# A change to a kernel

A Trainium2 kernel in raw Bass. Each change is traced through the code before it is run; then its result is given, and at the end why.

## The inputs

From the reference program:

~~~python
D_MODEL = 1024
BATCH = 1
SEQ = 256
DEPTH = 2
DEC_BATCH = 1
DEC_SEQ = 64
PAST_LEN = 512
CHUNK = 64
POOL_WINDOWS = (2, 4, 8, 16)
N_POOL_GROUPS = len(POOL_WINDOWS)
POOL_GW = D_MODEL // N_POOL_GROUPS
POOL_BUF = max(POOL_WINDOWS) - 1
WINDOW = 128
N_BACK = WINDOW // CHUNK
HEAD_DIM = 64
N_HEADS = D_MODEL // HEAD_DIM
N_KV_HEADS = 4
GROUP = N_HEADS // N_KV_HEADS
D_FF = 7 * D_MODEL // 2
N_EXPERTS = 8
TOP_K = 2
PLE_DIM = 256
EPS = 1e-6
N_A = DEPTH // 2
N_B = DEPTH - N_A
N_DENSE = (DEPTH + 1) // 2
N_MOE = DEPTH // 2
NEG = -1e30
kernel_name = 'yoco_pool_swa_sink_stream_step'
_drawn_inputs = setup_inputs
def setup_inputs(seed: int = 0) -> dict:
    key = jax.random.key(seed)
    ks = iter(jax.random.split(key, 40))
    f32 = jnp.float32
    def nrm(shape, scale=1.0):
        return jax.random.normal(next(ks), shape, f32) * scale
    kv_buf = _kv_buf_len()
    kvw = N_KV_HEADS * HEAD_DIM
    qw = N_HEADS * HEAD_DIM
    return {
        'x_prompt': nrm((BATCH, SEQ, D_MODEL)),
        'x_sample': nrm((DEC_BATCH, DEC_SEQ, D_MODEL)),
        'state_pool': nrm((N_A, DEC_BATCH, POOL_BUF, D_MODEL)),
        'cache_k': nrm((DEC_BATCH, kv_buf, N_KV_HEADS, HEAD_DIM)),
        'cache_v': nrm((DEC_BATCH, kv_buf, N_KV_HEADS, HEAD_DIM)),
        'p_prompt': nrm((DEPTH, BATCH, SEQ, PLE_DIM)),
        'p_sample': nrm((DEPTH, DEC_BATCH, DEC_SEQ, PLE_DIM)),
        'g_mix': 1.0 + nrm((DEPTH, D_MODEL), 0.05),
        'g_ffn': 1.0 + nrm((DEPTH, D_MODEL), 0.05),
        'g_ple': 1.0 + nrm((DEPTH, D_MODEL), 0.05),
        'g_kv': 1.0 + nrm((D_MODEL,), 0.05),
        'g_final': 1.0 + nrm((D_MODEL,), 0.05),
        'w_pool': nrm((N_A, N_POOL_GROUPS, POOL_GW, POOL_GW), POOL_GW ** -0.5),
        'pool_scale': 1.0 + nrm((N_A, D_MODEL), 0.1),
        'w_q': nrm((N_B, D_MODEL, qw), D_MODEL ** -0.5),
        'b_q': nrm((N_B, qw), 0.02),
        'w_k': nrm((D_MODEL, kvw), D_MODEL ** -0.5),
        'b_k': nrm((kvw,), 0.02),
        'w_v': nrm((D_MODEL, kvw), D_MODEL ** -0.5),
        'b_v': nrm((kvw,), 0.02),
        'w_o': nrm((N_B, qw, D_MODEL), qw ** -0.5),
        'sinks': nrm((N_B, N_HEADS), 0.5),
        'w1_dense': nrm((N_DENSE, D_MODEL, D_FF), D_MODEL ** -0.5),
        'w3_dense': nrm((N_DENSE, D_MODEL, D_FF), D_MODEL ** -0.5),
        'w2_dense': nrm((N_DENSE, D_FF, D_MODEL), D_FF ** -0.5),
        'w_router': nrm((N_MOE, D_MODEL, N_EXPERTS), D_MODEL ** -0.5),
        'b_router': nrm((N_MOE, N_EXPERTS), 0.01),
        'w1_moe': nrm((N_MOE, N_EXPERTS, D_MODEL, D_FF), D_MODEL ** -0.5),
        'w3_moe': nrm((N_MOE, N_EXPERTS, D_MODEL, D_FF), D_MODEL ** -0.5),
        'w2_moe': nrm((N_MOE, N_EXPERTS, D_FF, D_MODEL), D_FF ** -0.5),
        'w_ple_proj': nrm((DEPTH, PLE_DIM, D_MODEL), PLE_DIM ** -0.5),
        'w_ple_gate': nrm((DEPTH, D_MODEL, D_MODEL), D_MODEL ** -0.5),
    }
def setup_inputs(seed=0):
    import zlib
    import numpy as np
    out = dict(_drawn_inputs(seed))
    spreads = {}
    factors = {'g_ple': 2.957, 'b_q': 8.0, 'b_k': 3.053, 'sinks': 34.518, 'b_router': 4.858, 'b_v': 2.674}
    for name, (base, spread) in spreads.items():
        noise = np.random.default_rng([zlib.crc32(name.encode()), seed]).standard_normal(out[name].shape)
        drawn = base * np.exp(spread * noise) if base else spread * noise
        out[name] = __import__('jax').numpy.asarray(drawn.astype(out[name].dtype))
    for name, factor in factors.items():
        out[name] = (out[name] * factor).astype(out[name].dtype)
    return out
~~~

## The kernel

This version passes the check below. Parts that the changes do not touch are left out, as marked.

~~~python
import concourse.bass as bass
from concourse import mybir
from contextlib import ExitStack
F32 = mybir.dt.float32
F32R = mybir.dt.float32r
BF16 = mybir.dt.bfloat16
I32 = mybir.dt.int32
U32 = mybir.dt.uint32
ALU = mybir.AluOpType
ACT = mybir.ActivationFunctionType
AX = mybir.AxisListType
P = 128
D, TP, TS = 1024, 256, 64
T = TP + TS
KC = D // P
FF = 3584
FC = FF // P
NE = 8
# ... lines 19 to 26 left out
UNIT, NRAW, NSPL = 2048, 6, 3
# ... lines 28 to 38 left out
NBK = 7
SEQ = [("g", 0), ("u", 0)]
for _b in range(1, NBK):
    SEQ += [("g", _b), ("u", _b), ("d", _b - 1)]
SEQ += [("d", NBK - 1)]
NU = 2 * len(SEQ)
POS = {s: 2 * n for n, s in enumerate(SEQ)}
QBANK = (4, 6, 4, 6)
# ... lines 47 to 53 stand in the diff
NBACK = NU - 20
assert NU % NRAW == 0 and NU % NSPL == 0 and NRAW % NSPL == 0
RND = NU // NRAW
def build(nc, A):
    ctx = ExitStack()
    with ctx:
        def sb(name, shape, dt=F32):
            return ctx.enter_context(nc.sbuf_tensor("s_" + name, shape, dt))
        def sem(name):
            return ctx.enter_context(nc.semaphore(name))
        PS = ctx.enter_context(nc.psum_tensor("PS", [P, 8, 512], F32))
        raw = sb("raw", [P, NRAW, UNIT])
        Sh, Sl = sb("Sh", [P, NSPL, UNIT], F32R), sb("Sl", [P, NSPL, UNIT], F32R)
# ... lines 67 to 70 left out
        hT = sb("hT", [P, KC, T])
# ... lines 72 to 74 left out
        std = sb("std", [P, T])
        rstd = sb("rstd", [P, T])
        spare = sb("spare", [P, 16])
        eps = sb("eps", [P, 1])
        ones = sb("ones", [P, P])
        ident = sb("ident", [P, P])
        tri = sb("tri", [P, P])
# ... lines 82 to 88 stand in the diff
        trib = sb("trib", [P, P], BF16)
        valid = sb("valid", [P, 3, NE])
        sinks = sb("sinks", [P, 40])
        st = sb("st", [P, 50])
        lg = sb("lg", [P, 3, NE])
        top = sb("top", [P, 3, NE])
        topi = sb("topi", [P, 3, NE], U32)
        rt = sb("rt", [P, 3, 4])
# ... lines 97 to 106 left out
        sn, gs = sb("sn", [P, 2]), sb("gs", [P, 1])
        ix, ixn, ixs = sb("ix", [P, 1], U32), sb("ixn", [P, 1], U32), sb("ixs", [P, 1], U32)
# ... lines 109 to 122 left out
        tail, head = view(G, 7 * D + 8 * BAND, 4 * TS, 4), view(G, 7 * D + 8 * BAND + 4 * TS, 16)
# ... lines 124 to 132 left out
        def squared(k):
            return sq3 if k < 5 else hT
        NKEY = TP + 128 + TS
# ... lines 136 to 151 left out
        x_loaded = [sem("x_loaded0"), sem("x_loaded1")]
        rows_loaded = [sem(f"rows_loaded{t}") for t in range(3)]
        g_loaded, ssq_ready, std3_ready, hrows_ready = sem("g_loaded"), sem("ssq_ready"), sem("std3_ready"), sem("hrows_ready")
        built, inv_ready, head_ready, bands, band_done = sem("built"), sem("inv_ready"), sem("head_ready"), sem("bands"), sem("band_done")
        vec_loaded, small_loaded, hist_loaded, p_loaded, cache_loaded = (sem(n) for n in (
            "vec_loaded", "small_loaded", "hist_loaded", "p_loaded", "cache_loaded"))
        raw_loaded = [sem(f"raw_loaded{s}") for s in range(NRAW)]
        pool_stored, kv_stored, y_stored = sem("pool_stored"), sem("kv_stored"), sem("y_stored")
        hi_ready, lo_ready, unit_done = sem("hi_ready"), sem("lo_ready"), sem("unit_done")
        slots_freed = sem("slots_freed")
        half_done, part_done, kv_left = sem("half_done"), sem("part_done"), sem("kv_left")
        consts, chain = sem("consts"), sem("chain")
        sq_ready, stat_done, std_ready, x_ready = sem("sq_ready"), sem("stat_done"), sem("std_ready"), sem("x_ready")
        sum_ready, sgr_ready, gm_ready, gsc_ready, kvs_ready, qs_ready = (sem(n) for n in ("sum_ready", "sgr_ready", "gm_ready", "gsc_ready", "kvs_ready", "qs_ready"))
        h_ready, hh_ready, hl_ready = sem("h_ready"), sem("hh_ready"), sem("hl_ready")
        ph_ready, pl_ready = sem("ph_ready"), sem("pl_ready")
        silu_done, gu_ready, gh_ready, gl_ready = sem("silu_done"), sem("gu_ready"), sem("gh_ready"), sem("gl_ready")
        eple_ready, sig_ready = sem("eple_ready"), sem("sig_ready")
        k_ready, vT_ready, vt_done, v_ready, q_ready = (sem(n) for n in ("k_ready", "vT_ready", "vt_done", "v_ready", "q_ready"))
# ... lines 171 to 176 stand in the diff
        ixs_ready, ixn_ready, empty_ready = sem("ixs_ready"), sem("ixn_ready"), sem("empty_ready")
        rows_stored, xrow_loaded, ix_ready, sn_ready, fetch_begun = sem("rows_stored"), sem("xrow_loaded"), sem("ix_ready"), sem("sn_ready"), sem("fetch_begun")
        msilu_done, gum_ready, t_done, th_ready, tl_ready = (sem(n) for n in ("msilu_done", "gum_ready", "t_done", "th_ready", "tl_ready"))
        P_ready, gath_done, xh_ready, xl_ready, slots_done, gs_ready = (sem(n) for n in (
            "P_ready", "gath_done", "xh_ready", "xl_ready", "slots_done", "gs_ready"))
        y_ready, y_summed, y_back, yT_done, y_added, stepped = (sem(n) for n in (
            "y_ready", "y_summed", "y_back", "yT_done", "y_added", "stepped"))
        number_ready, number_done, number_taken = sem("number_ready"), sem("number_done"), sem("number_taken")
        rs_ready, yfirst_ready, ysecond_ready = sem("rs_ready"), sem("yfirst_ready"), sem("ysecond_ready")
        PT_ready, yh_ready, yl_ready, scat_done, gate_ready, gpart_ready = (sem(n) for n in (
# ... lines 187 to 189 left out
        def _(sp):
# ... lines 191 to 200 left out
            def expert(e, n, r=0):
                load(Q_MOE + n, A["w_moe"][bass.ds(e * NU + n, 1)].rearrange("a p n -> p (a n)"), r)
            for t in range(3):
                r = TS if t == 2 else P
# ... lines 205 to 215 left out
            sp.dma_start(br[:, :], A["br"]).then_inc(small_loaded, 16)
            sp.dma_start(sinks[:, :], A["sinks"]).then_inc(small_loaded, 16)
            sp.dma_start(wr[:, :, :], A["w_router"].rearrange("(k p) n -> p k n", p=P)).then_inc(small_loaded, 16)
# ... lines 219 to 243 left out
            for t in range(3):
                r = TS if t == 2 else P
# ... lines 246 to 250 left out
            with sp.Fori(0, m * NE + (NE - 1)) as i:
                for n in range(NRAW, NU):
                    expert(i % NE, n, i * RND)
                for n in range(NRAW):
                    load(Q_MOE + NU + n, A["w_moe"][bass.ds(((i + 1) % NE) * NU + n, 1)].rearrange("a p n -> p (a n)"), i * RND)
            last = m * (NE * RND) + (NE - 1) * RND
            for n in range(NRAW, NU):
                expert(NE - 1, n, last)
                if n == NBACK - 4:
                    sp.wait_ge(y_summed, m * (16 * NE) + (64 + 16 * (NE - 1)))
                    for t in range(3):
                        r = TS if t == 2 else P
                        sp.dma_start(yback[0:r, t, :], y_dram[P * t:P * t + r, :]).then_inc(y_back, 16)
            for n in range(4):
                load(Q_MOE + NU + n, A["w_trunk"][Q_MOE + n], last)
            for t in range(3):
                r = TS if t == 2 else P
# ... lines 268 to 275 left out
        def _(pool):
            pool.memset(ones[:, :], 1.0).then_inc(consts, 1)
            pool.memset(eps[:, :], EPS).then_inc(consts, 1)
            pool.iota(iota_i[:, :], pattern=[[1, 16]], base=1, channel_multiplier=0).then_inc(consts, 1)
            pool.dma_start(hrows[TS:TS + HIST, 2, :], A["hist"]).then_inc(hist_loaded, 16)
# ... lines 281 to 285 left out
            pool.wait_ge(consts, 3)
            pool.affine_select(out=ident[:, :], in_=ones[:, :], compare_op=ALU.is_equal, fill=0.0, base=0,
                               pattern=[[-1, P]], channel_multiplier=1).then_inc(consts, 1)
# ... lines 289 to 300 left out
            pool.iota(iota[:, :], pattern=[[1, T]], base=0, channel_multiplier=0,
                      allow_small_or_imprecise_dtypes=True).then_inc(consts, 1)
            pool.iota(slot[:, :], pattern=[[0, 1]], base=0, channel_multiplier=1,
                      allow_small_or_imprecise_dtypes=True).then_inc(consts, 1)
            pool.iota(tg[:, :, 0], pattern=[[0, 3]], base=0, channel_multiplier=1,
                      allow_small_or_imprecise_dtypes=True).then_inc(consts, 1)
            pool.iota(tg[:, :, 1], pattern=[[P, 3]], base=-T, channel_multiplier=0,
                      allow_small_or_imprecise_dtypes=True).then_inc(consts, 1)
            pool.wait_ge(consts, 4)
            pool.affine_select(out=tri[:, :], in_=ones[:, :], compare_op=ALU.is_gt, fill=0.0, base=0,
                               pattern=[[1, P]], channel_multiplier=-1).then_inc(consts, 1)
            pool.memset(valid[:, :, :], 1.0).then_inc(consts, 1)
            pool.memset(onesb[:, :], 1.0).then_inc(consts, 1)
            pool.wait_ge(consts, 11)
            pool.tensor_copy(trib[:, :], tri[:, :]).then_inc(consts, 1)
            pool.wait_ge(consts, 12)
            pool.memset(valid[TS:P, 2, :], 0.0).then_inc(consts, 1)
            pool.wait_ge(consts, 13)
            pool.memset(lg[:, :, :], 0.0).then_inc(consts, 1)
            pool.wait_ge(hrows_ready, 3)
            pool.dma_start(A["pool_prompt"], hrows[P - HIST:P, 1, :]).then_inc(pool_stored, 16)
            pool.dma_start(A["pool_sample"], hrows[TS - HIST:TS, 2, :]).then_inc(pool_stored, 16)
            pool.wait_ge(unit_done, Q_PROJ + 1)
            pool.memset(xrow, 0.0).then_inc(consts, 1)
            pool.wait_ge(consts, NCONST + 2)
# ... lines 326 to 329 left out
            def gather_rows(count):
                pool.wait_ge(ix_ready, count)
                pool.sem_inc(fetch_begun, 1)
                pool.indirect_dma_start(xrow, None, rows_dram, bass.IndirectOffsetOnAxis(ix[:, 0:1], 0)).then_inc(xrow_loaded, 16)
# ... lines 334 to 346 left out
            with pool.Fori(0, m * NE + (NE - 1)) as i:
# ... lines 348 to 352 left out
                pool.indirect_dma_start(y_dram, bass.IndirectOffsetOnAxis(ixs[:, 0:1], 0), yrow, None,
                                        compute_op=ALU.add).then_inc(y_summed, 16)
        @block.scalar
        def _(act):
# ... lines 357 to 360 left out
            def hi(q, r=0):
# ... lines 362 to 364 left out
                for o in (0, UNIT // 2):
                    nc.scalar.activation(Sh[:, q % NSPL, o:o + UNIT // 2], raw[:, q % NRAW, o:o + UNIT // 2], ACT.Copy).then_inc(hi_ready, 1)
            tables = [0]
            def table(f):
                tables[0] += 1
                nc.scalar.activation(spare[:, tables[0]:tables[0] + 1], eps[:, :], f)
# ... lines 371 to 374 left out
            def root(k):
                act.wait_ge(stat_done, k + 1)
                nc.scalar.activation(std[:, :], PS[:, STATB[k], 0:T], ACT.Sqrt, bias=eps[:, :], scale=1.0 / D).then_inc(std_ready, 1)
            def root_columns(k):
                act.wait_ge(stat_done, k + 1)
                nc.scalar.activation(stdc[:, 0:2], PS[:, STATB[k], 0:2], ACT.Sqrt, bias=eps[:, :], scale=1.0 / D)
                nc.scalar.activation(stdc[0:TS, 2:3], PS[0:TS, STATB[k], 2:3], ACT.Sqrt, bias=eps[0:TS, :], scale=1.0 / D).then_inc(std_ready, 1)
            def weighted(g, k, c0, c1):
                out = hT if k == 4 else xw
                for c in range(c0, c1):
                    act.wait_ge(x_ready, KC * (k - 1) + c + 1)
                    nc.scalar.activation(out[:, c, :], xT[:, c, :], ACT.Copy, scale=vec[:, g, c:c + 1]).then_inc(h_ready, 1)
            def high_g(s, g, k, c0=0, c1=KC):
                for c in range(c0, c1):
                    act.wait_ge(x_ready, KC * (k - 1) + (c | (k == 1)) + 1)
                    nc.scalar.activation(operand(Ah, s, c), xT[:, c, :], ACT.Copy, scale=vec[:, g, c:c + 1]).then_inc(hh_ready, 1)
            act.wait_ge(consts, 2)
# ... lines 392 to 399 left out
            for c in range(KC):
                act.wait_ge(band_done, c + 1)
                nc.scalar.activation(Ah3[:, c, :], PS[:, c, 0:T], ACT.Copy).then_inc(hh_ready, 1)
# ... lines 403 to 413 left out
            def high_gu(d, src):
                o = GUOFF[d]
                nc.scalar.activation(view(Ah, o, 2 * T), src, ACT.Copy).then_inc(gh_ready, 1)
# ... lines 417 to 444 left out
            nc.scalar.activation(view(Ah, PA[0], 2 * T), pT[:, :], ACT.Copy).then_inc(ph_ready, 1)
            def embedding(layer, q, n):
# ... lines 447 to 451 left out
                nc.scalar.activation(ep3s[layer][:, c, :], PS[:, EBANK[n] if layer else c, 0:T], ACT.Copy).then_inc(eple_ready, 1)
            def gate_phase(layer, k, s, g, q, r, ahead):
# ... lines 454 to 460 left out
                table(ACT.Sqrt)
# ... lines 462 to 475 left out
                if layer:
# ... lines 477 to 479 left out
                    table(ACT.Sqrt)
                    root_columns(k + 1)
                    act.wait_ge(rs_ready, 2)
                    for t in range(3):
                        r = TS if t == 2 else P
                        act.wait_ge(hrow_done, 7 + t)
                        nc.scalar.activation(yrows[0:r, t, 0:512], PS[0:r, t, :], ACT.Copy, scale=rsc[0:r, t:t + 1]).then_inc(yfirst_ready, 1)
# ... lines 487 to 490 left out
            table(ACT.Sqrt)
# ... lines 492 to 503 left out
            for a in range(2):
                nc.scalar.activation(kTt[:, a, 0:TP], hT[:, a, 0:TP], ACT.Identity, bias=vec[:, B_K, a:a + 1])
                nc.scalar.activation(kTt[:, a, TP + 128:NKEY], hT[:, a, TP:T], ACT.Identity,
                                     bias=vec[:, B_K, a:a + 1]).then_inc(k_ready, 1)
            act.wait_ge(kvs_ready, 2)
            for a in range(2):
                nc.scalar.activation(vT[:, a, :], hT[:, 2 + a, :], ACT.Identity, bias=vec[:, B_V, a:a + 1]).then_inc(vT_ready, 1)
            hi(Q_V + 3)
            act.wait_ge(p_loaded, 32)
            nc.scalar.activation(view(Ah, PA[1], 2 * T), pT[:, :], ACT.Copy).then_inc(ph_ready, 1)
            def query(u):
                act.wait_ge(qs_ready, u + 1)
                for c in (2 * u, 2 * u + 1):
                    nc.scalar.activation(qT[:, c, :], hT[:, 4 + 2 * (u % 2) + c % 2, :], ACT.Identity, bias=vec[:, B_Q, c:c + 1]).then_inc(q_ready, 1)
                if u < 3:
                    hi(Q_Q + u + 3)
            def exps(j):
# ... lines 521 to 525 left out
                for h in range(2):
                    nc.scalar.activation(pp[:, b0 + h, 0:256], PS[:, b0 + h, 0:256], ACT.Exp, scale=0.125,
                                         bias=neg[:, h:h + 1], accum_out=acc[:, h:h + 1])
                    nc.scalar.activation(pp[:, b0 + h, 256:384], PS[:, b0 + h, 256:384], ACT.Exp, scale=0.125,
                                         bias=neg[:, 2 + h:3 + h], accum_out=acc[:, 2 + h:3 + h])
                nc.scalar.activation(psm[:, j % 2, 0:192].rearrange("p (b n) -> p b n", b=2), PS[:, b0:b0 + 2, 384:480], ACT.Exp,
                                     scale=0.125, bias=neg[:, 4:5], accum_out=acc[:, 4:5])
                nc.scalar.activation(st[:, o + 20:o + 25], st[:, o + 10:o + 15], ACT.Exp).then_inc(exp_done, 1)
            def high_o(j):
                act.wait_ge(pv_done, j + 1)
                nc.scalar.activation(Ah3[:, j, :], PS[:, PVBANK[j % 2], 0:T], ACT.Copy).then_inc(oh_ready, 1)
            table(ACT.Exp)
# ... lines 538 to 543 left out
            for j in range(KC):
                if 1 <= j < KC - 1:
                    exps(j + 1)
                for n in range(2):
                    act.wait_ge(pT_done, 2 * j + n + 1)
                    nc.scalar.activation(pTr[:, 2 * (j % 2) + n, :], PS[:, 5 + n, :], ACT.Copy).then_inc(pT_ready, 1)
                if j:
                    high_o(j - 1)
            high_o(KC - 1)
            hi(Q_O + 2)
            table(ACT.Sqrt)
            hi(Q_O + 3)
            for u in range(4):
                for c in (2 * u, 2 * u + 1):
                    squares(4, c, c + 1)
# ... lines 559 to 566 stand in the diff
                r = TS if t == 2 else P
# ... lines 568 to 576 stand in the diff
                nc.scalar.activation(view(Ah, 512 * hf, 512), PS[:, 1 + 3 * hf, :], ACT.Copy).then_inc(xh_ready, 1)
            hi(Q_O + 6)
            for n in range(KC):
                embedding(1, Q_EMB, n)
            high_x(0, 1)
            high_x(1, 2)
            hi(Q_O + 7)
            act.wait_ge(routed, 1)
            m = act.value_load(extra[0:1, 0:1], min_val=0, max_val=2)
            def turn(at, last):
                def high_t(b):
                    act.wait_ge(t_done, at(NBK) + (b + 1))
                    nc.scalar.activation(view(Ah, 1024 + 512 * (b % 2), 512), PS[:, 0, :], ACT.Copy).then_inc(th_ready, 1)
                for n in range(NU):
                    kind, b = SEQ[n // 2]
                    if n % 2 and kind == "g":
                        act.wait_ge(unit_done, at(NU) + (Q_MOE + n + 1))
# ... lines 594 to 596 left out
                    if n == NU - 4:
# ... lines 598 to 601 left out
                    if n == NU - 1:
                        act.wait_ge(unit_done, at(NU) + (Q_MOE + NU))
# ... lines 604 to 606 left out
                        for hf in range(2):
                            if last:
                                nc.scalar.activation(view(ysh, 512 * hf, 512), PS[:, 6 + hf, :], ACT.Copy, scale=gs[:, 0:1]).then_inc(yh_ready, 1)
                            else:
                                nc.scalar.activation(yrow[:, 512 * hf:512 * hf + 512], PS[:, 6 + hf, :], ACT.Copy,
# ... lines 612 to 617 left out
            gate_phase(1, 5, 5, G_PLE1, Q_MOE + NU - 1, end, False)
        @block.tensor
        def _(pe):
            def mm(out, w, m, start, stop, **kw):
                return nc.tensor.matmul(out, w, m, start=start, stop=stop, **kw)
            def mm3(out, wh, wl, xh, xl, start, stop, **kw):
                mm(out, wh, xh, start, False, **kw)
                mm(out, wh, xl, False, False, **kw)
                return mm(out, wl, xh, False, stop, **kw)
# ... lines 627 to 635 left out
            def norm(k):
                pe.wait_ge(sum_ready, k)
                mm(PS[:, STATB[k], 0:T], ones[:, :], squared(k)[:, 0, :], True, True).then_inc(stat_done, 1)
            def norm_columns(k):
                pe.wait_ge(sum_ready, k)
                for t in range(3):
                    r = TS if t == 2 else P
                    last = mm(PS[0:r, STATB[k], t:t + 1], squared(k)[:, 0, P * t:P * t + r], ones[:, 0:1], True, True)
                last.then_inc(stat_done, 1)
            def banded(t, c):
                g, r = c // 2, TS + HIST if t == 2 else P
                o, n, w = ((0, BAND, first), (P, P, steady), (TP, TS, tail))[t]
                return mm(PS[:, c, o:o + n], hrows[0:r, t, P * c:P * c + P], w[0:r, g, 0:n], t == 0, t == 2, skip_group_check=True)
# ... lines 649 to 673 left out
            pe.wait_ge(consts, NCONST)
# ... lines 675 to 761 left out
            def gate_phase(layer, k, s, q, r):
# ... lines 763 to 776 left out
                if layer:
                    def turned(t, c, bank):
                        r = TS if t == 2 else P
                        return nc.tensor.transpose(PS[0:r, bank, P * (c % 4):P * (c % 4) + P], xw[:, c, P * t:P * t + r], ident[:, :])
                    pe.wait_ge(h_ready, KC + 4)
# ... lines 782 to 785 left out
                    pe.wait_ge(h_ready, KC + 7)
# ... lines 787 to 790 left out
                    norm_columns(k + 1)
                    pe.wait_ge(h_ready, KC + 8)
# ... lines 793 to 799 left out
            def scores(j):
                a, b0 = j // 4, 2 * (j % 2)
                def part(b, half, c0, cols, q0, keys):
                    o = 64 * b
                    return mm(PS[64 * half:64 * half + 64, b0 + b, c0:c0 + cols], qT[o:o + 64, j, q0:q0 + 64],
                              kTt[o:o + 64, a, keys:keys + cols], True, True, skip_group_check=True)
                def sample(b, half):
                    o = 64 * b
                    return mm(PS[o:o + 64, b0 + half, 384:480], qT[o:o + 64, j, TP:T],
                              kTt[o:o + 64, a, TP + 96 * half:TP + 96 * half + 96], True, True, skip_group_check=True)
# ... lines 810 to 823 left out
            for u in range(4):
# ... lines 825 to 838 left out
                if u == 1:
                    pe.wait_ge(vT_ready, 2)
                    for t in range(3):
                        n = TS if t == 2 else P
                        for a in range(2):
                            o = 256 * (t % 2) + P * a
                            last = nc.tensor.transpose(PS[0:n, t // 2, o:o + P], vT[:, a, P * t:P * t + n], ident[:, :])
                    last.then_inc(vt_done, 1)
            def transposed(j):
                for n in range(2):
# ... lines 849 to 853 left out
                    for blk in range(4):
                        src = psm[:, j % 2, P * n:P * n + P] if blk == 3 else pp[:, 2 * (j % 2) + n, P * blk:P * blk + P]
                        last = nc.tensor.transpose(PS[:, 5 + n, P * blk:P * blk + P], src, ident[:, :])
                    last.then_inc(pT_done, 1)
            def outputs(j):
# ... lines 859 to 862 left out
                for step in range(5):
                    for b in range(2):
                        o, h, bank = 64 * b, 2 * (j % 2) + b, PVBANK[j % 2]
                        vc = slice(64 * (2 * a + b), 64 * (2 * a + b) + 64)
                        if step < 2:
                            mm(PS[o:o + 64, bank, P:2 * P], vv[:, step, vc], pTr[:, h, P * step:P * step + P], step == 0, step == 1, skip_group_check=True)
                        elif step == 2:
                            mm(PS[o:o + 64, bank, 0:P], vv[:, 0, vc], pTr[:, h, 2 * P:3 * P], True, True, skip_group_check=True)
                        elif step == 3:
                            mm(PS[o:o + 64, bank, TP:T], vv[:, 3, vc], pTr[:, 2 * (j % 2), 384 + o:384 + o + 64], True, False, skip_group_check=True)
                        else:
                            last = mm(PS[o:o + 64, bank, TP:T], vv[0:64, 2, vc], pTr[0:64, 2 * (j % 2) + 1, 384 + o:384 + o + 64], False, True, skip_group_check=True)
# ... lines 875 to 880 left out
                transposed(j)
                if j:
                    outputs(j - 1)
            outputs(KC - 1)
            def rows(half):
                for t in range(3):
                    r = TS if t == 2 else P
# ... lines 888 to 915 stand in the diff
                for i in range(min(t, 2) + 1):
                    w = trib if i == t else onesb
                    last = mm(PS[:, 1, 8 * t:8 * t + 8], w[:, :], sel[:, i, :], i == 0, i == min(t, 2))
            last.then_inc(pos_done, 1)
            def gather(count):
                pe.wait_ge(xrow_loaded, count * 16)
                for hf in range(2):
                    for c in range(4):
                        last = nc.tensor.transpose(PS[:, 1 + 3 * hf, P * c:P * c + P], xrow[:, 512 * hf + P * c:512 * hf + P * c + P], ident[:, :])
                    last.then_inc(gath_done, 1)
            def slot_info():
                for t in range(3):
                    last = mm(PS[:, 1, 0:5], Pm[:, t, :], tg[:, t, :], t == 0, t == 2)
# ... lines 929 to 931 left out
            for t in range(3):
                last = mm(PS[:, 1, 0:2], Pm[:, t, :], tg[:, t, 0:2], t == 0, t == 2)
            last.then_inc(number_done, 1)
# ... lines 935 to 943 left out
            def turn(at, last):
# ... lines 945 to 956 left out
                def transposes(b):
                    pe.wait_ge(gum_ready, at(NBK) + (b + 2))
                    pe.wait_ge(tl_ready, at(NBK) + (b + 1))
                    for q in range(4):
                        done = nc.tensor.transpose(PS[:, 0, P * q:P * q + P], gum[:, b % 2, P * q:P * q + P], ident[:, :])
                    done.then_inc(t_done, 1)
                def down(b, h):
# ... lines 964 to 968 left out
                    for f in range(2):
                        if POS["d", b] + h == NU - 4 and f == 1:
# ... lines 971 to 976 left out
                def earlier(c):
# ... lines 978 to 981 left out
                    for t in range(3):
                        r = TS if t == 2 else P
                        done = nc.tensor.transpose(PS[:, 1, P * t:P * t + r], yback[0:r, t, P * c:P * c + P], ident[0:r, 0:r])
                    done.then_inc(yT_done, 1)
                for kind, b in SEQ:
                    if kind == "u" and b:
                        transposes(b - 1)
                    if POS[kind, b] == NU - 4 and not last:
# ... lines 990 to 1008 left out
            for c in range(KC):
# ... lines 1010 to 1012 left out
                mm(PS[:, c, 0:T], ysh[:, o], PT[:, :], True, False)
                mm(PS[:, c, 0:T], ysl[:, o], PT[:, :], False, True).then_inc(scat_done, 1)
            gate_phase(1, 5, 5, Q_MOE + NU - 1, end)
        @block.vector
        def _(v):
# ... lines 1018 to 1022 left out
            def lo(q, r=0):
                for half in range(2):
                    v.wait_ge(hi_ready, r * (2 * NRAW) + (2 * q + half + 1))
                    o = half * (UNIT // 2)
                    last = nc.vector.tensor_tensor(Sl[:, q % NSPL, o:o + UNIT // 2], raw[:, q % NRAW, o:o + UNIT // 2],
                                                   Sh[:, q % NSPL, o:o + UNIT // 2].bitcast(F32), ALU.subtract)
# ... lines 1029 to 1031 left out
            def norm(k):
                v.wait_ge(std_ready, k + 1)
                link(nc.vector.reciprocal(rstd[:, :], std[:, :]))
# ... lines 1035 to 1038 left out
            def tree(k):
                v.wait_ge(sq_ready, KC * k + KC)
                q3 = squared(k)
                for n in (4, 2):
                    link(nc.vector.tensor_tensor(q3[:, 0:n, :], q3[:, 0:n, :], q3[:, n:2 * n, :], ALU.add))
                nc.vector.tensor_tensor(q3[:, 0, :], q3[:, 0, :], q3[:, 1, :], ALU.add).then_inc(sum_ready, 1)
            def added(k, c):
                v.wait_ge(sq_ready, KC * k + c + 1)
                ins = nc.vector.tensor_tensor(squared(k)[:, 0, :], squared(k)[:, 0, :], squared(k)[:, c, :], ALU.add)
# ... lines 1048 to 1054 left out
            v.wait_ge(consts, 3)
# ... lines 1056 to 1058 left out
            link(nc.vector.tensor_tensor(head, head, ident[:, 0:16], ALU.subtract))
            def band(g, w):
# ... lines 1061 to 1063 left out
                nc.vector.tensor_copy(tail[0:TS, g, :], steady[0:TS, g, 0:TS])
                nc.vector.tensor_copy(tail[TS:TS + HIST, g, :], steady[TS:TS + HIST, g, BAND - TS:BAND]).then_inc(bands, 1)
            def normed(t):
                r = TS if t == 2 else P
# ... lines 1068 to 1085 left out
            for c in range(KC):
# ... lines 1087 to 1094 left out
                else:
                    v.wait_ge(unit_done, Q_POOL + 1)
                nc.vector.scalar_tensor_tensor(out=xT[:, c, :], in0=PS[:, c, 0:T], scalar=vec[:, POOL_SC, c:c + 1],
                                               in1=xT[:, c, :], op0=ALU.mult, op1=ALU.add).then_inc(x_ready, 1)
                if c > 4:
                    low_g(1, G_FFN0, c - 1)
            low_g(1, G_FFN0, KC - 1)
# ... lines 1102 to 1107 stand in the diff
                v.wait_ge(silu_done, r * 6 + (2 * b + 4))
                nc.vector.tensor_tensor(sg, sg, rstd2, ALU.mult).then_inc(sgr_ready, 1)
                v.wait_ge(sgr_ready, r * 3 + (b + 1))
                v.wait_ge(unit_done, r * 6 + (Q_UP + 2 * b + 2))
                nc.vector.tensor_tensor(out, sg, PS[:, bank:bank + 2, 0:T], ALU.mult).then_inc(gu_ready, 2)
            def gate_scaled(r, b):
                bank = 4 if isinstance(r, int) and r == 0 and b == 1 else 0
# ... lines 1115 to 1151 left out
            for c in range(KC):
# ... lines 1153 to 1156 left out
                nc.vector.tensor_tensor(xT[:, c, :], xT[:, c, :], PS[:, (c + 4) % 8, 0:T], ALU.add).then_inc(x_ready, 1)
# ... lines 1158 to 1160 left out
            def gate_phase(layer, k, s, g, q, r, ahead):
# ... lines 1162 to 1167 left out
                for c in range(KC + 1):
# ... lines 1169 to 1174 left out
                    if c:
# ... lines 1176 to 1179 left out
                        nc.vector.tensor_tensor(xT[:, d, :], xT[:, d, :], gtm[:, d % 2, :], ALU.add).then_inc(x_ready, 1)
# ... lines 1181 to 1196 left out
            for a in range(2):
                nc.vector.tensor_tensor(hT[:, 2 * a:2 * a + 2, :], PS[:, 2 * a:2 * a + 2, 0:T], rstd2, ALU.mult).then_inc(kvs_ready, 1)
# ... lines 1199 to 1202 left out
            def query_scaled(u):
# ... lines 1204 to 1206 left out
                nc.vector.tensor_tensor(hT[:, 4 + 2 * (u % 2):6 + 2 * (u % 2), :], PS[:, QBANK[u]:QBANK[u] + 2, 0:T], rstd2,
# ... lines 1208 to 1215 left out
            nc.vector.tensor_copy(vv[0:TS, 2, :], PS[0:TS, 1, 0:256]).then_inc(v_ready, 1)
# ... lines 1217 to 1226 left out
            v.wait_ge(small_loaded, 48)
            def maxima(j):
# ... lines 1229 to 1231 left out
                nc.vector.reduce_max(mx[:, 0:2], PS[:, b0:b0 + 2, 0:256], AX.X)
                nc.vector.reduce_max(mx[:, 2:4], PS[:, b0:b0 + 2, 256:384], AX.X)
                link(nc.vector.reduce_max(mx[:, 4:5], PS[:, b0:b0 + 2, 384:480], AX.XY))
# ... lines 1235 to 1237 left out
            def probabilities(j):
# ... lines 1239 to 1241 left out
                link(nc.vector.tensor_tensor(acc, acc, es, ALU.add))
# ... lines 1243 to 1263 left out
            for u in range(4):
                for c in (2 * u, 2 * u + 1):
# ... lines 1266 to 1269 left out
                    nc.vector.tensor_tensor(xT[:, c, :], xT[:, c, :], PS[:, c % 4, 0:T], ALU.add).then_inc(x_ready, 1)
                    if c >= 2:
                        added(4, c - 1)
                if u < 2:
                    lo(Q_O + u + 4)
            added(4, KC - 1)
            v.wait_ge(std_ready, 5)
            nc.vector.reciprocal(rsc[:, 0:2], stdc[:, 0:2])
            link(nc.vector.reciprocal(rsc[0:TS, 2:3], stdc[0:TS, 2:3]))
            v.sem_inc(rs_ready, 1)
            v.wait_ge(consts, NCONST + 2)
# ... lines 1281 to 1287 stand in the diff
                last = nc.vector.max(top[:, t, :], lg[:, t, :])
            link(last)
            for t in range(3):
                last = nc.vector.max_index(topi[:, t, :], top[:, t, :], lg[:, t, :])
            link(last)
            nc.vector.tensor_tensor(rt[:, :, 0], top[:, :, 1], top[:, :, 0], ALU.subtract).then_inc(top_ready, 1)
            link(nc.vector.tensor_copy(rt[:, :, 2:4], topi[:, :, 0:2]))
            numbers = iota[:, None, 0:NE].broadcast_to([P, 3, NE])
            def column(c):
                return rt[:, :, c:c + 1].broadcast_to([P, 3, NE])
            nc.vector.tensor_tensor(gate[:, :, :], numbers, column(2), ALU.is_equal)
            link(nc.vector.tensor_tensor(oh[:, :, :], numbers, column(3), ALU.is_equal))
            link(nc.vector.tensor_tensor(eq[:, :, :], gate[:, :, :], oh[:, :, :], ALU.add))
            nc.vector.tensor_tensor(sel[:, :, :], eq[:, :, :], valid[:, :, :], ALU.mult).then_inc(sel_ready, 1)
            v.wait_ge(pos_done, 1)
            link(nc.vector.scalar_tensor_tensor(out=posm[:, :, :], in0=PS[:, 1, 0:24].rearrange("p (t e) -> p t e", t=3), scalar=1.0,
                                                in1=sel[:, :, :], op0=ALU.add, op1=ALU.mult))
            nc.vector.tensor_scalar(posm[:, :, :], posm[:, :, :], -1.0, None, ALU.add).then_inc(stepped, 1)
            link(nc.vector.reduce_max(cnt[0:1, 0:1], PS[0:1, 1, 24:32], AX.X))
            def one_hots(e, steps):
# ... lines 1308 to 1312 left out
                nc.vector.tensor_scalar(posm[:, :, bass.ds(e, 1)], posm[:, :, bass.ds(e, 1)], float(-P), None, ALU.add).then_inc(stepped, 1)
# ... lines 1314 to 1316 left out
            def take_slots(count):
                v.wait_ge(slots_done, count)
                nc.vector.reduce_sum(sn[:, 0:1], PS[:, 1, 0:2], AX.X)
                nc.vector.reduce_sum(sn[:, 1:2], PS[:, 1, 2:5], AX.X).then_inc(sn_ready, 1)
                v.wait_ge(sn_ready, count)
                nc.vector.tensor_scalar(ix[:, :], sn[:, 0:1], float(T), float(T - 1), ALU.add, ALU.min).then_inc(ix_ready, 1)
            def place_slots(count):
                nc.vector.scalar_tensor_tensor(out=empty[:, :], in0=sn[:, 0:1], scalar=0.0, in1=slot[:, :],
                                               op0=ALU.is_ge, op1=ALU.mult).then_inc(empty_ready, 1)
                v.wait_ge(empty_ready, count)
                nc.vector.scalar_tensor_tensor(out=ixn[:, :], in0=sn[:, 0:1], scalar=float(T), in1=empty[:, :],
                                               op0=ALU.add, op1=ALU.add).then_inc(ixn_ready, 1)
            def use_gates(count):
                nc.vector.tensor_copy(gs[:, :], sn[:, 1:2]).then_inc(gs_ready, 1)
            v.wait_ge(stepped, 1)
# ... lines 1332 to 1337 stand in the diff
            link(nc.vector.tensor_tensor(rt[:, :, 1], rt[:, :, 1], rt[:, :, 0], ALU.mult))
# ... lines 1339 to 1348 stand in the diff
            nc.vector.tensor_copy(extra[0:1, 0:1], cnt[0:1, 3:4]).then_inc(routed, 1)
            v.wait_ge(gpart_ready, 4)
            nc.vector.tensor_copy(tg[:, :, 2:5], gpart[:, :, 0:1, :]).then_inc(P_ready, 1)
            v.wait_ge(P_ready, 1)
            nc.vector.tensor_scalar(posm[:, :, 0:1], posm[:, :, 0:1], float(-P), None, ALU.add).then_inc(stepped, 1)
            v.wait_ge(slots_done, 1)
            nc.vector.reduce_sum(sn[:, 1:2], PS[:, 1, 2:5], AX.X).then_inc(sn_ready, 1)
            v.wait_ge(sn_ready, 1)
# ... lines 1357 to 1364 left out
            def turn(at, last, following=None):
# ... lines 1366 to 1369 left out
                for n in range(NU):
                    kind, b = SEQ[n // 2]
                    if n % 2 and kind == "u":
                        v.wait_ge(msilu_done, at(NBK) + (b + 1))
                        v.wait_ge(unit_done, at(NU) + (Q_MOE + n + 1))
# ... lines 1375 to 1377 left out
                    if last:
                        if n == 0:
                            nc.vector.tensor_scalar(PT[:, :], iota[:, :], -float(T), sn[:, 0:1], ALU.add, ALU.is_equal).then_inc(PT_ready, 1)
                        if n % 2 == 0 and 0 <= n - NBACK < 2 * KC:
                            c = (n - NBACK) // 2
                            v.wait_ge(yT_done, c + 1)
                            nc.vector.tensor_tensor(xT[:, c, :], xT[:, c, :], PS[:, 1, 0:T], ALU.add).then_inc(y_added, 1)
                    else:
                        if n == NU // 2:
# ... lines 1387 to 1395 left out
                    if n == NU - 4:
# ... lines 1397 to 1400 left out
                    if n == NU - 1:
# ... lines 1402 to 1410 left out
                    if not last or n < NU - 1:
# ... lines 1412 to 1415 left out
            for c in range(KC):
                v.wait_ge(scat_done, c + 1)
                nc.vector.tensor_tensor(xT[:, c, :], xT[:, c, :], PS[:, c, 0:T], ALU.add).then_inc(x_ready, 1)
# ... lines 1419 to 1421 left out
            lo(Q_MOE + NU - 1 + NSPL, m * (NE * RND) + (NE - 1) * RND)
            gate_phase(1, 5, 5, G_PLE1, Q_MOE + NU - 1, m * (NE * RND) + (NE - 1) * RND, False)
# ... lines 1424 to 1426 left out
            nc.vector.reciprocal(rsc[:, 0:2], stdc[:, 0:2])
            link(nc.vector.reciprocal(rsc[0:TS, 2:3], stdc[0:TS, 2:3]))
            v.sem_inc(rs_ready, 1)
            for t in range(3):
                r = TS if t == 2 else P
                v.wait_ge(hrow_done, 10 + t)
                nc.vector.tensor_scalar(yrows[0:r, t, 512:D], PS[0:r, 3 + t, :], rsc[0:r, t:t + 1], None, ALU.mult).then_inc(ysecond_ready, 1)
def kernel(**inputs):
    import numpy as np
    import concourse.bacc as bacc
    from concourse.bass_utils import run_bass_kernel_spmd as run
    a = {k: np.asarray(x) for k, x in inputs.items()}
    def chunks(x):
        return x.reshape(KC, P).T
    heads = [(2 * aa + b) * 4 + r for aa in range(2) for r in range(4) for b in range(2)]
    bq = a["b_q"][0].reshape(16, 64)[heads].reshape(KC, P).T
    bk = np.zeros((P, KC), a["b_k"].dtype)
    bk[:, 0:2] = a["b_k"].reshape(2, P).T
    bv = np.zeros((P, KC), a["b_v"].dtype)
    bv[:, 0:2] = a["b_v"].reshape(2, P).T
# ... lines 1447 to 1449 left out
    sink = np.zeros((P, 40), sk.dtype)
# ... lines 1451 to 1454 left out
    def rows(w, n):
        return w.reshape(n, -1, P, w.shape[1]).transpose(0, 2, 1, 3).reshape(n, P, UNIT)
    def columns(w, u):
        return rows(w[:, 256 * u:256 * u + 256], 1)
    wq = a["w_q"][0].reshape(D, 16, 64)[:, heads].reshape(D, D)
    wo = a["w_o"][0].reshape(16, 64, D)[heads].reshape(D, D)
    moe = np.empty((NE, NU, P, UNIT), a["w1_moe"].dtype)
    for n in range(NU):
        kind, b = SEQ[n // 2]
        h = n % 2
        if kind == "d":
            o = 512 * b + 256 * h
            moe[:, n] = rows(a["w2_moe"][0][:, o:o + 256].reshape(NE * 256, D), NE)
        else:
            w = a["w1_moe" if kind == "g" else "w3_moe"][0][:, 512 * h:512 * h + 512, 512 * b:512 * b + 512]
            moe[:, n] = rows(w.reshape(NE * 512, 512), NE)
    ins = {
        "x_rows": np.concatenate([a["x_prompt"][0], a["x_sample"][0]], 0),
        "g_rows": np.broadcast_to(a["g_mix"][0], (P, D)),
        "xT": np.concatenate([a["x_prompt"][0], a["x_sample"][0]], 0).T.reshape(KC, P, T).transpose(1, 0, 2).reshape(P, KC * T),
        "pT": np.concatenate([a["p_prompt"][:, 0], a["p_sample"][:, 0]], 1).transpose(0, 2, 1),
        "hist": a["state_pool"][0, 0],
        "vec": np.stack(vecs, 1),
        "br": np.broadcast_to(a["b_router"][0], (P, NE)),
        "sinks": sink,
        "cache_kT": a["cache_k"][0].transpose(1, 2, 0).reshape(256, 128),
        "cache_v": a["cache_v"][0].reshape(128, 256),
        "w_trunk": np.concatenate(
            [rows(a["w_pool"][0].reshape(D, 256), 1)]
            + [columns(a[w][0], u) for u in range(NUP) for w in ("w1_dense", "w3_dense")]
# ... lines 1485 to 1491 stand in the diff
    nc = bacc.Bacc("TRN2", target_bir_lowering=False, num_devices=1)
    A, arrays = {}, {}
    for name, x in ins.items():
        arrays["in_" + name] = np.ascontiguousarray(x)
        A[name] = nc.dram_tensor("in_" + name, x.shape, mybir.dt.from_np(x.dtype), kind="ExternalInput").ap()
    for name, shape in outs.items():
        A[name] = nc.dram_tensor("out_" + name, shape, F32, kind="ExternalOutput").ap()
    build(nc, A)
    r = run(nc, [arrays], core_ids=[0]).results[0]
    o = {name: np.asarray(r["out_" + name]) for name in outs}
    y = o["y"]
    def keys(x):
        return np.ascontiguousarray(x.reshape(4, 64, 128).transpose(2, 0, 1))[None]
    return (np.ascontiguousarray(y[:TP])[None], np.ascontiguousarray(y[TP:])[None],
            o["pool_prompt"][None, None], o["pool_sample"][None, None],
            keys(o["kT_prompt"]), o["v_prompt"].reshape(1, 128, 4, 64), keys(o["kT_sample"]), o["v_sample"].reshape(1, 128, 4, 64))
~~~

## The check

Each version is built for the chip and then run in the instruction-level simulator with its race detector on. The run must end, and the outputs must be finite and agree with the reference within bounds. A version can fail by a data race, a semaphore race, a deadlock, NaN or inf, wrong values, a read of memory that it has not written, or a refusal by the build. The simulator fills memory that was never written with NaN and refuses most reads of bytes that still belong to an earlier tile.

## Change 1, to the kernel above

~~~diff
--- before.py
+++ after.py
@@ -47,7 +47,7 @@
 PVBANK = (7, 4)
 ORDS = ((4, 5, 6, 7, 0, 1, 2, 3), (0, 1, 2, 3, 4, 5, 6, 7))
 EBANK = (4, 0, 5, 2, 6, 3, 4, 0)
-LBANK = (7, 1, 7)
+LGROUP = 32
 STATB = {1: 7, 2: 7, 3: 7, 4: 1, 5: 7, 6: 7}
 assert POS["d", 0] == KC
 NSLOT = NU // 2 + 3
@@ -82,7 +82,8 @@
         iota_i = sb("iota_i", [P, 16], I32)
         inv = sb("inv", [P, 16])
         iota = sb("iota", [P, T])
-        wr = sb("wr", [P, KC, NE])
+        wr = sb("wr", [P, KC, LGROUP])
+        fold = sb("fold", [P, NE])
         br = sb("br", [P, NE])
         stdc, rsc = sb("stdc", [P, 3]), sb("rsc", [P, 3])
         onesb = sb("onesb", [P, P], BF16)
@@ -171,6 +172,7 @@
         masked, crossed = sem("masked"), sem("crossed")
         score_done, max_ready, exp_done, p_ready = sem("score_done"), sem("max_ready"), sem("exp_done"), sem("p_ready")
         pT_done, pT_ready, pv_done, oh_ready, ol_ready = sem("pT_done"), sem("pT_ready"), sem("pv_done"), sem("oh_ready"), sem("ol_ready")
+        fold_ready, part_logits, part_moved = sem("fold_ready"), sem("part_logits"), sem("part_moved")
         lg_done, top_ready, gexp_ready, sel_ready, pos_done, routed = (sem(n) for n in (
             "lg_done", "top_ready", "gexp_ready", "sel_ready", "pos_done", "routed"))
         hrow_done, hrow_ready = sem("hrow_done"), sem("hrow_ready")
@@ -559,8 +561,9 @@
                     weighted(G_FFN1, 4, c, c + 1)
                 if u < 2:
                     hi(Q_O + u + 4)
+            act.wait_ge(part_logits, 1)
+            nc.scalar.activation(std[:, :], PS[:, 7, 0:T], ACT.Copy).then_inc(part_moved, 1)
             root_columns(4)
-            table(ACT.Exp)
             act.wait_ge(rs_ready, 1)
             for n in range(6):
                 t, half = n // 2, n % 2
@@ -568,9 +571,9 @@
                 act.wait_ge(hrow_done, 4 + t if half else t + 1)
                 nc.scalar.activation(hrow[0:r, t, 512 * half:512 * half + 512], PS[0:r, EBANK[n], :], ACT.Copy,
                                      scale=rsc[0:r, t:t + 1]).then_inc(hrow_ready, 1)
-                if n == 3:
-                    act.wait_ge(top_ready, 1)
-                    nc.scalar.activation(rt[:, :, 1], rt[:, :, 0], ACT.Exp).then_inc(gexp_ready, 1)
+            table(ACT.Exp)
+            act.wait_ge(top_ready, 1)
+            nc.scalar.activation(rt[:, :, 1], rt[:, :, 0], ACT.Exp).then_inc(gexp_ready, 1)
             table(ACT.Silu)
             def high_x(hf, count):
                 act.wait_ge(gath_done, count)
@@ -888,28 +891,31 @@
                     for q in range(4):
                         last = nc.tensor.transpose(PS[0:r, EBANK[2 * t + half], P * q:P * q + P], hT[:, 4 * half + q, P * t:P * t + r], ident[:, :])
                     last.then_inc(hrow_done, 1)
-            def logits(k0, k1, blocks):
-                for k in range(k0, k1):
-                    for t in blocks:
-                        r = TS if t == 2 else P
-                        last = mm(PS[0:r, LBANK[t], 8 + NE * t:8 + NE * t + NE], hT[:, k, P * t:P * t + r], wr[:, k, :], k == 0, k == KC - 1,
-                                  skip_group_check=True)
-                return last
+            def logits(k):
+                o = LGROUP * (k % 4)
+                return mm(PS[o:o + LGROUP, 7, 0:T], wr[:, k, :], hT[:, k, :], k < 4, k >= 4, skip_group_check=True)
+            def folded():
+                for t in range(3):
+                    r = TS if t == 2 else P
+                    last = mm(PS[0:r, 1, 8 + NE * t:8 + NE * t + NE], std[:, P * t:P * t + r], fold[:, :], True, True)
+                last.then_inc(lg_done, 1)
             for u in range(4):
                 wh, wl = unit(Q_O + u, KC)
                 if u >= 2:
                     pe.wait_ge(x_ready, 3 * KC + 2 * u - 2)
                 for f in range(2):
                     dense(PS[:, 2 * (u % 2) + f, 0:T], wh, wl, f, Ah3, Al3, (ol_ready, 0)).then_inc(unit_done if f else half_done, 1)
-            pe.wait_ge(h_ready, 4)
+            pe.wait_ge(small_loaded, 48)
+            pe.wait_ge(h_ready, KC - 1)
+            for k in range(KC - 1):
+                logits(k)
+            pe.wait_ge(h_ready, KC)
+            logits(KC - 1).then_inc(part_logits, 1)
+            norm_columns(4)
+            pe.wait_ge(fold_ready, 1)
+            pe.wait_ge(part_moved, 1)
+            folded()
             rows(0)
-            pe.wait_ge(small_loaded, 48)
-            pe.wait_ge(h_ready, 6)
-            logits(0, 6, (0, 1))
-            pe.wait_ge(h_ready, KC)
-            logits(6, KC, (0, 1))
-            norm_columns(4)
-            logits(0, KC, (2,)).then_inc(lg_done, 1)
             rows(1)
             pe.wait_ge(sel_ready, 1)
             for t in range(4):
@@ -1102,6 +1108,8 @@
             tree(1)
             lo(3)
             norm(1)
+            v.wait_ge(consts, 4)
+            nc.vector.reduce_sum(fold[:, :], ident[:, :].rearrange("p (g e) -> p e g", g=4)[:, 0:NE, :], AX.X).then_inc(fold_ready, 1)
             v.wait_ge(pool_stored, 32)
             def glu_dense(r, b, out):
                 bank = 6 if isinstance(r, int) and r == 0 and b == 1 else 2
@@ -1281,7 +1289,7 @@
             v.wait_ge(lg_done, 1)
             for t in range(3):
                 r = TS if t == 2 else P
-                last = nc.vector.scalar_tensor_tensor(out=lg[0:r, t, :], in0=PS[0:r, LBANK[t], 8 + NE * t:8 + NE * t + NE], scalar=rsc[0:r, t:t + 1],
+                last = nc.vector.scalar_tensor_tensor(out=lg[0:r, t, :], in0=PS[0:r, 1, 8 + NE * t:8 + NE * t + NE], scalar=rsc[0:r, t:t + 1],
                                                       in1=br[0:r, :], op0=ALU.mult, op1=ALU.add)
             link(last)
             for t in range(3):
@@ -1332,6 +1340,10 @@
             for t in range(3):
                 last = nc.vector.tensor_scalar(Pm[:, t, :], iota[:, 0:P], posm[:, t, 0:1], None, ALU.is_equal)
             last.then_inc(number_ready, 1)
+            v.wait_ge(number_done, 1)
+            nc.vector.reduce_sum(sn[:, 0:1], PS[:, 1, 0:2], AX.X).then_inc(number_taken, 1)
+            v.wait_ge(number_taken, 1)
+            nc.vector.tensor_scalar(ix[:, :], sn[:, 0:1], float(T), float(T - 1), ALU.add, ALU.min).then_inc(ix_ready, 1)
             v.wait_ge(gexp_ready, 1)
             link(nc.vector.tensor_scalar(rt[:, :, 0], rt[:, :, 1], 1.0, None, ALU.add))
             link(nc.vector.reciprocal(rt[:, :, 0], rt[:, :, 0]))
@@ -1339,10 +1351,6 @@
             nc.vector.tensor_tensor(gate[:, :, :], gate[:, :, :], column(0), ALU.mult)
             link(nc.vector.tensor_tensor(oh[:, :, :], oh[:, :, :], column(1), ALU.mult))
             nc.vector.tensor_tensor(gate[:, :, :], gate[:, :, :], oh[:, :, :], ALU.add).then_inc(gate_ready, 1)
-            v.wait_ge(number_done, 1)
-            nc.vector.reduce_sum(sn[:, 0:1], PS[:, 1, 0:2], AX.X).then_inc(number_taken, 1)
-            v.wait_ge(number_taken, 1)
-            nc.vector.tensor_scalar(ix[:, :], sn[:, 0:1], float(T), float(T - 1), ALU.add, ALU.min).then_inc(ix_ready, 1)
             nc.vector.tensor_scalar(cnt[0:1, 1:2], cnt[0:1, 0:1], float(P), None, ALU.is_gt)
             link(nc.vector.tensor_scalar(cnt[0:1, 2:3], cnt[0:1, 0:1], float(2 * P), None, ALU.is_gt))
             link(nc.vector.tensor_tensor(cnt[0:1, 3:4], cnt[0:1, 1:2], cnt[0:1, 2:3], ALU.add))
@@ -1485,7 +1493,7 @@
             + [rows(a["w2_dense"][0], NUP), rows(a["w_ple_proj"][0], 1)] + [columns(a["w_ple_gate"][0], u) for u in range(4)]
             + [rows(a["w_k"], 1), rows(a["w_v"], 1)] + [columns(wq, u) for u in range(4)] + [columns(wo, u) for u in range(4)]
             + [rows(a["w_ple_proj"][1], 1)] + [columns(a["w_ple_gate"][1], u) for u in range(4)], 0),
-        "w_moe": moe.reshape(NE * NU, P, UNIT), "w_router": a["w_router"][0],
+        "w_moe": moe.reshape(NE * NU, P, UNIT), "w_router": np.pad(a["w_router"][0], ((0, 0), (0, LGROUP - NE))),
     }
     outs = {"y": (T, D), "pool_prompt": (HIST, D), "pool_sample": (HIST, D), "kT_prompt": (256, 128), "kT_sample": (256, 128),
             "v_prompt": (128, 256), "v_sample": (128, 256)}
~~~

### Trace

1. Hunks in order.
 - `LBANK = (7, 1, 7)` becomes `LGROUP = 32`.
 - `wr` grows from [P, 8, 8] to [P, 8, 32], and `fold` [P, 8] is new. SBUF grows by 800 bytes per partition.
 - Semaphores `fold_ready`, `part_logits` and `part_moved` are added.
 - ScalarE: a copy of bank 7 into `std` stands before `root_columns(4)`, and the Exp table and the gate Exp move behind the six `hrow` copies.
 - TensorE: logits go to bank 7 in four column groups, `folded()` writes bank 1 at columns 8 to 31, and `rows(0)` moves behind it.
 - VectorE: `fold` is built after `norm(1)`, all three `lg` blocks read bank 1, and the number/`ix` block moves ahead of `gexp_ready`.
 - Host: `w_router` is padded to 32 columns.

2. Is the new router matmul legal and right? `wr[:, k, :]` is [128, 32] stationary and `hT[:, k, :]` is [128, 320] moving, so the output is 32 partitions by 320 columns in bank 7, 1280 bytes. For k = 0, 1, 2, 3 the offset is 0, 32, 64, 96 with start true; k = 4 to 7 returns to the same offsets with start false and stop true. The Trainium skill's PSUM page says a start clears bits only for the bank and the quadrants written, so the four open groups lie in separate quadrants and do not clear each other. Partition 32g+e, column t holds the sum of chunks g and g+4.

3. Does `fold` recombine them? `ident` viewed as "p (g e) -> p e g" with g=4 is [P, 32, 4]. Its first 8 rows summed over g give 1 where p mod 32 equals e < 8. `folded()` contracts `std[:, P*t:P*t+r]` (128 by r) with `fold` (128 by 8), giving tokens by experts. Shapes and values match. Padded rows are zero and meet zero rows of `fold`. `wr` is loaded by the existing DMA with n = 32, matching the padded host array, and TensorE waits `small_loaded` 48 first.

4. Is `fold` built from a finished `ident`? Pool's fourth increment of `consts` belongs to `ident`, VectorE waits for 4, and TensorE waits `fold_ready` 1 before reading `fold`. This read is ordered.

5. Does overwriting `std` hit a reader? Its earlier reader is the VectorE reciprocal in `norm`. The copy waits `part_logits`, which follows `h_ready` KC, which follows the layer's `x_ready` increments, all later on VectorE. Later stat work on TensorE is queued behind `folded()`, and a later `root` waits on its `stat_done`. The name is free in this window.

6. Is bank 7 free for logits? `high_o` for odd j reads bank 4 and for j = 6 bank 7. The output dense units follow on `ol_ready` and use banks 0 to 3. The only reader afterwards is the ScalarE copy behind `part_logits`, and the embedding banks in `EBANK` are 4, 0, 5, 2, 6, 3, 4, 0. Bank 7 is in order.

7. Bank 1 next. `STATB[4]` is 1, so `norm_columns(4)` writes bank 1, columns 0 to 2, and increments `stat_done` to 5. TensorE then executes `pe.wait_ge(fold_ready, 1)`, `pe.wait_ge(part_moved, 1)`, and `folded()` writes `PS[0:r, 1, 8 + NE * t:...]`: bank 1, columns 8-15, 16-23, 24-31, over quadrants 0-3 for t = 0, 1.

8. ScalarE meanwhile: wait `part_logits`, copy bank 7 with `part_moved` incremented at its completion, then `root_columns(4)`. That waits `stat_done` 5 and reads `PS[:, 1, 0:2]` and `PS[0:TS, 1, 2:3]`. Is there a line that makes `folded()` wait for these reads? Completion of the reads raises `std_ready`, which VectorE waits for; TensorE's waits between `norm_columns(4)` and `folded()` are `fold_ready` (raised long before) and `part_moved` (raised before the reads). Nothing holds TensorE back.

9. Timing both ways. If `stat_done` comes first, `part_moved` releases TensorE exactly when ScalarE proceeds to the reads. If the copy ends first, the last matmul of `norm_columns(4)` raises `stat_done`, ScalarE begins reading, and TensorE goes straight on to `folded()`. In either case a TensorE write and a ScalarE read of bank 1 in the same quadrants start about together.

10. Do disjoint columns excuse it? The bytes differ: 0-2 against 8-31. The PSUM page states that a collision goes by bank and quadrant, different columns included, that hardware does not arbitrate, and that a semaphore must guard the bank. So this is an unordered PSUM bank conflict. In the earlier version the matmuls after `norm_columns(4)` were `logits(0, KC, (2,))`, and `LBANK[2]` was 7, away from the bank that ScalarE reads.

11. Does VectorE add another conflict there? Its `lg` reads follow `lg_done`, raised by the last folded matmul, and `rsc` is written after `std_ready`, so it is behind the ScalarE reads. `rows(1)` uses banks 0, 2, 3. The position sums return to bank 1 only after `sel_ready`. These are ordered.

12. Does the moved gate Exp deadlock? ScalarE now needs `hrow_done` up to 6 first. `rows(0)` and `rows(1)` both precede TensorE's `sel_ready` wait and need nothing from the Exp. `top_ready` needs `lg_done`, `std_ready` and the VectorE chain, all ahead. The cycle does not form in the printed lines.

13. The number block: VectorE raises `number_ready`, then waits `number_done` before producing `gate_ready`. The number matmul reads `Pm` and `tg[:, t, 0:2]`, both present by then. The waits just before it, lines 929 to 931, are left out. After it, `gather` writes bank 1 only once `xrow_loaded` follows `ix_ready`, behind the VectorE read of bank 1.

14. Forecast: the arithmetic, capacity growth and waits elsewhere hold. The fault met first should be the bank 1 overlap between `folded()` on TensorE and `root_columns(4)` on ScalarE, which no wait orders on any schedule. What could still let it pass is a detector that counts only shared bytes, since the columns are disjoint.

Verdict before the run: it fails with a data race (chance of passing: 20 in 100).

### Result

The version failed with a data race.

~~~text
PsumBankConflict: PSUM bank conflict (core 0): Activation READ(PS) and the earlier PE WRITE(PS) both use PSUM bank 1, partitions 0-31, and nothing orders them: the earlier instruction is PE instruction #3070 and engine Activation is only synchronized with PE instructions through #3068.
Prior Instruction I-5346 :  PE Matmult out=[dt.float32@PS_set+528:[[4096, 128], [1, 8]]] in=[dt.float32@s_fold_set:[[8, 128], [1, 8]], dt.float32@s_std_set+128:[[320, 128], [1, 128]]] start_tensor_calc=True stop_tensor_calc=True tile_size=(128, 128) tile_position=(0, 0) 
Current Instruction I-1817 : ACT Activation wait:S[stat_done]>=5 out=[dt.float32@s_stdc_set:[[3, 128], [1, 2]]] in=[dt.float32@PS_set+512:[[4096, 128], [1, 2]], dt.float32@s_eps_set:[[1, 128], [1, 1]], 0.0009765625, 0] func=ActivationFunctionType.Sqrt 
~~~

## Trying a fix

Steps 8 to 10 found this fault. The PE write is `folded()` for t = 0: `PS_set+528` is bank 1, column 16, though partitions 0-31 are named. The Activation read, `PS_set+512`, is `root_columns(4)`, which waits only `stat_done` 5. The repair must hold TensorE until `std_ready` reaches 5.

~~~diff
--- before.py
+++ after.py
@@ -915,4 +915,5 @@
             pe.wait_ge(fold_ready, 1)
             pe.wait_ge(part_moved, 1)
+            pe.wait_ge(std_ready, 5)
             folded()
             rows(0)
~~~

The fifth `std_ready` is raised by the second Sqrt of `root_columns(4)`, behind the first one in ScalarE's queue, so `folded()` follows both reads of bank 1. ScalarE needs only `part_logits` and `stat_done` 5, both raised earlier by TensorE, so no cycle forms. The sixth increment needs a later statistic and so comes after the new wait. What remains is a second fault in the moved number block or in left-out lines. Chance of passing: 86 in 100.

The patched version passed the check.

The run confirms that TensorE's wait for `std_ready` 5 ends the conflict; the patched version was not run on a chip. It cures the fault and gives up any overlap of `folded()` and `rows(0)` with the `root_columns(4)` reads. "`folded()` for t = 0" is false: column 16 is 8 + 8 × 1, so t = 1. "The repair must hold TensorE until `std_ready` reaches 5" is too strong, for another place is ScalarE: with `root_columns(4)` before the copy, `part_moved` would follow the reads (not run).

## Why change 1 failed

The Trainium skill's PSUM page sets the rule by bank and 32-partition quadrant, whichever columns are touched. Before the change the bank 1 logits were issued ahead of `norm_columns(4)`, and only the t = 2 logits, in bank 7, came between it and `rows(1)`.

A chip would be exposed too: the PSUM page reports a collision error and mostly wrong read data when the accesses coincide (not run).

The trace in hindsight. Steps 7 to 10 decided it. Step 6 says of bank 7 "The only reader afterwards is the ScalarE copy"; that is false, since `turn` later reads `PS[:, 6 + hf, :]`, bank 7 at hf = 1, and `STATB` puts norms 5 and 6 there. The slip does not touch the finding. Step 14's doubt is settled: the detector counts the bank, although the columns are disjoint. Step 13 is partly open, because the lines around the number matmul are left out; the patched version keeps that moved block and passed.

To carry over. When an access moves into a PSUM bank that another engine reads or writes, check that a wait on the completion of one access orders the two, by bank and quadrant and not by columns; a semaphore that the other engine raises before its access does not cover it.
